# A change to a kernel

A Trainium2 kernel in Tile. Each change is traced through the code before it is run; then its result is given, and at the end why.

## The reference

~~~python
import jax, jax.numpy as jnp
from jax import lax
import numpy as np
D_MODEL = 1024
BATCH = 1
SEQ = 1024
DEPTH = 1
ATT_HEAD_DIM = 64
D_ATT = D_MODEL // 2
N_ATT_HEADS = D_ATT // ATT_HEAD_DIM
D_CONV = D_MODEL // 2
N_CONV_GROUPS = 8
CONV_WIDTH = 31
Q_BLOCK = 128
LN_EPS = 1e-5
GATE_INIT_STD = 0.02
DEEPNORM_ALPHA = (2 * DEPTH) ** 0.25
DEEPNORM_BETA = (8 * DEPTH) ** -0.25
IN_WIDTHS = (D_ATT, D_ATT, D_ATT, D_ATT, D_CONV, D_CONV, D_CONV, D_MODEL, D_MODEL)
D_IN = sum(IN_WIDTHS)
kernel_name = 'stickbreak_conformer_gated_hybrid'
def _split_points():
    pts, acc = [], 0
    for w in IN_WIDTHS[:-1]:
        acc += w
        pts.append(acc)
    return pts
def layer_norm(x, g, b):
    xf = x.astype(jnp.float32)
    mu = jnp.mean(xf, axis=-1, keepdims=True)
    var = jnp.mean(jnp.square(xf - mu), axis=-1, keepdims=True)
    return ((xf - mu) * lax.rsqrt(var + LN_EPS) * g + b).astype(x.dtype)
def stick_breaking_attention(q, k, v):
    S = q.shape[1]
    scale = ATT_HEAD_DIM ** -0.5
    outs = []
    for blk in range(S // Q_BLOCK):
        q0 = blk * Q_BLOCK
        q1 = q0 + Q_BLOCK
        qb = q[:, q0:q1]
        kb = k[:, :q1]
        vb = v[:, :q1]
        z = jnp.einsum('bthd,bshd->bhts', qb, kb).astype(jnp.float32) * scale
        t_pos = q0 + jnp.arange(Q_BLOCK)[:, None]
        s_pos = jnp.arange(q1)[None, :]
        causal = s_pos < t_pos
        log_fail = jnp.where(causal, jax.nn.log_sigmoid(-z), 0.0)
        later = lax.cumsum(log_fail, axis=3, reverse=True) - log_fail
        w = jnp.where(causal, jnp.exp(jax.nn.log_sigmoid(z) + later), 0.0)
        outs.append(jnp.einsum('bhts,bshd->bthd', w.astype(vb.dtype), vb))
    return jnp.concatenate(outs, axis=1)
def causal_depthwise_conv(u, w, b):
    C = u.shape[-1]
    up = jnp.pad(u, ((0, 0), (CONV_WIDTH - 1, 0), (0, 0)))
    out = lax.conv_general_dilated(up, w[:, None, :].astype(u.dtype), window_strides=(1,), padding='VALID',
                                   dimension_numbers=('NWC', 'WIO', 'NWC'), feature_group_count=C)
    return out + b
def hybrid_layer(x, w_in, b_in, conv_w, conv_b, conv_ln_g, conv_ln_b,
                 w_att_proj, w_conv_proj, b_conv_proj, w_out, ln_g, ln_b):
    B, S, _ = x.shape
    u = jnp.einsum('bsd,de->bse', x, w_in) + b_in
    q, k, v, z_att, glu_a, glu_b, z_conv, g_att, g_conv = jnp.split(u, _split_points(), axis=-1)
    heads = lambda t: t.reshape(B, S, N_ATT_HEADS, ATT_HEAD_DIM)
    att = stick_breaking_attention(heads(q), heads(k), heads(v)).reshape(B, S, D_ATT)
    att_branch = jnp.einsum('bsc,cd->bsd', att * jax.nn.silu(z_att), w_att_proj)
    c = glu_a * jax.nn.sigmoid(glu_b)
    c = causal_depthwise_conv(c, conv_w, conv_b)
    c = jax.nn.silu(layer_norm(c, conv_ln_g, conv_ln_b))
    conv_branch = jnp.einsum('bsc,cd->bsd', c * jax.nn.silu(z_conv), w_conv_proj) + b_conv_proj
    merged = jax.nn.sigmoid(g_att) * att_branch + jax.nn.sigmoid(g_conv) * conv_branch
    y = jnp.einsum('bsd,de->bse', merged, w_out)
    return layer_norm(DEEPNORM_ALPHA * x + y, ln_g, ln_b)
def setup_inputs(seed: int = 0) -> dict:
    key = jax.random.key(seed)
    ks = jax.random.split(key, 13)
    L, D = DEPTH, D_MODEL
    nrm = lambda k, shape, s: jax.random.normal(k, shape, jnp.float32) * s
    x = nrm(ks[0], (BATCH, SEQ, D), 1.0)
    col_scale = jnp.ones((D_IN,), jnp.float32).at[2 * D_ATT:3 * D_ATT].set(DEEPNORM_BETA)
    w_in = nrm(ks[1], (L, D, D_IN), D ** -0.5) * col_scale
    b_in = nrm(ks[2], (L, D_IN), GATE_INIT_STD)
    conv_w = nrm(ks[3], (L, CONV_WIDTH, D_CONV), CONV_WIDTH ** -0.5)
    conv_b = nrm(ks[4], (L, D_CONV), GATE_INIT_STD)
    conv_ln_g = 1.0 + nrm(ks[5], (L, D_CONV), GATE_INIT_STD)
    conv_ln_b = nrm(ks[6], (L, D_CONV), GATE_INIT_STD)
    w_att_proj = nrm(ks[7], (L, D_ATT, D), D_ATT ** -0.5 * DEEPNORM_BETA)
    w_conv_proj = nrm(ks[8], (L, D_CONV, D), D_CONV ** -0.5 * DEEPNORM_BETA)
    b_conv_proj = nrm(ks[9], (L, D), GATE_INIT_STD)
    w_out = nrm(ks[10], (L, D, D), D ** -0.5 * DEEPNORM_BETA)
    ln_g = 1.0 + nrm(ks[11], (L, D), GATE_INIT_STD)
    ln_b = nrm(ks[12], (L, D), GATE_INIT_STD)
    return {'x': x, 'w_in': w_in, 'b_in': b_in, 'conv_w': conv_w, 'conv_b': conv_b,
            'conv_ln_g': conv_ln_g, 'conv_ln_b': conv_ln_b, 'w_att_proj': w_att_proj,
            'w_conv_proj': w_conv_proj, 'b_conv_proj': b_conv_proj, 'w_out': w_out,
            'ln_g': ln_g, 'ln_b': ln_b}
def reference(x, w_in, b_in, conv_w, conv_b, conv_ln_g, conv_ln_b,
              w_att_proj, w_conv_proj, b_conv_proj, w_out, ln_g, ln_b):
    for l in range(DEPTH):
        x = hybrid_layer(x, w_in[l], b_in[l], conv_w[l], conv_b[l], conv_ln_g[l], conv_ln_b[l],
                         w_att_proj[l], w_conv_proj[l], b_conv_proj[l], w_out[l], ln_g[l], ln_b[l])
    return x
_first_inputs = setup_inputs
def setup_inputs(seed=0):
    import zlib
    import numpy as np
    out = dict(_first_inputs(seed))
    spreads = {}
    factors = {'b_in': 8.0,
     'conv_b': 8.0,
     'conv_ln_g': 8.0,
     'conv_ln_b': 8.0,
     'b_conv_proj': 8.0,
     'ln_g': 2.829,
     'ln_b': 2.887}
    for name, (base, spread) in spreads.items():
        noise = np.random.default_rng([zlib.crc32(name.encode()), seed]).standard_normal(out[name].shape)
        drawn = base * np.exp(spread * noise) if base else spread * noise
        out[name] = __import__('jax').numpy.asarray(drawn.astype(out[name].dtype))
    for name, factor in factors.items():
        out[name] = (out[name] * factor).astype(out[name].dtype)
    return out
_narrow_inputs = setup_inputs
def setup_inputs(seed=0):
    out = dict(_narrow_inputs(seed))
    wider = {'conv_ln_g': 6.31, 'conv_ln_b': 6.52, 'ln_g': 3.18, 'ln_b': 3.18}
    for name, times in wider.items():
        mean = out[name].mean()
        out[name] = (mean + times * (out[name] - mean)).astype(out[name].dtype)
    return out
_drawn_inputs = setup_inputs
def setup_inputs(seed=0):
    import zlib
    import numpy as np
    out = dict(_drawn_inputs(seed))
    spreads = {}
    factors = {}
    for name, (base, spread) in spreads.items():
        noise = np.random.default_rng([zlib.crc32(name.encode()), seed]).standard_normal(out[name].shape)
        drawn = base * np.exp(spread * noise) if base else spread * noise
        out[name] = __import__('jax').numpy.asarray(drawn.astype(out[name].dtype))
    for name, factor in factors.items():
        out[name] = (out[name] * factor).astype(out[name].dtype)
    return out
~~~

## The kernel

This version passes the check below. Parts that the changes do not touch are left out, as marked.

~~~python
import heapq
from collections import deque
from contextlib import ExitStack
import concourse.bass as bass
import concourse.tile as tile
from concourse import mybir
from concourse._compat import with_exitstack
F32 = mybir.dt.float32
F32R = mybir.dt.float32r
AF = mybir.ActivationFunctionType
ALU = mybir.AluOpType
P = 128
S = 1024
D = 1024
NK = D // P
H = 8
DH = 64
NT = S // P
NC = 4
TAPS = 31
HALF = 512
SCALE = DH ** -0.5
ALPHA = 2.0 ** 0.25
EPS = 1e-5
QK0, ZATT0, GLUB0, GLUA0, ZCONV0, GA0, GC0 = 0, 8, 12, 16, 20, 24, 32
CONVB, LNG, LNB, BCP, CONVW = 40, 44, 48, 52, 60
NVEC = CONVW + NC * TAPS
N_BLK, N_HF, N_RAW, N_SPL = 43, 8, 2, 5
N_F, N_W = 3, 5
N_PAIR = 2
A_LOW, C_LOW, O_LOW = "V", "G", "V"
O_FROM = 2
N_DIRECT = 10
DMA_RING = 4096
N_TAIL = 128
N_WARM = 7
GUARD = 150
W_LAND = 3000
class Timeline:
    FIXED = {"A": (50, 0.834, 145), "V": (70, 1.042, 90), "G": (100, 2.2, 0)}
    def __init__(self):
        self.t = 0.0
        self.free = {"A": 0.0, "V": 0.0, "G": 0.0}
        self.queue = {"A": [], "V": [], "G": []}
        self.events = []
        self.pe = deque()
        self.seq = 0
        self.now = 0.0
    def at(self, when, fn):
        self.seq += 1
        heapq.heappush(self.events, (when, self.seq, fn))
    def cost(self, eng, after, n, per=None, extra=0, late=0):
        fixed, rate, lat = self.FIXED[eng]
        start = max(self.free[eng], after + 70)
        self.free[eng] = start + fixed + extra + (rate if per is None else per) * n
        return self.free[eng] + lat + late
    def spawn(self, gen, when=0.0):
        self.at(when, lambda: self.step(gen, when, True))
    def step(self, gen, now, first=False):
        try:
            w = gen.send(None if first else now)
        except StopIteration:
            return
        if callable(w):
            self.pe.append((w, lambda: self.at(self.t + 165, lambda: self.step(gen, self.t + 165))))
        elif isinstance(w, (int, float)):
            self.at(w, lambda: self.step(gen, w))
        else:
            ops = w if isinstance(w, list) else [w]
            left = [len(ops), now]
            def done(e):
                left[0] -= 1
                left[1] = max(left[1], e)
                if not left[0]:
                    self.step(gen, left[1])
            for o in ops:
                self.seq += 1
                self.queue[o[0]].append((o[1], self.seq, now, o, done))
    def next(self):
        best, what = (self.events[0][0], None) if self.events else (float("inf"), None)
        for eng, q in self.queue.items():
            if q:
                when = max(self.free[eng], min(i[2] for i in q))
                if when < best:
                    best, what = when, eng
        return best, what
    def run(self):
        while True:
            when, eng = self.next()
            if when > self.t:
                return
            self.now = max(self.now, when)
            if eng is None:
                if not self.events:
                    return
                heapq.heappop(self.events)[2]()
                continue
            q = self.queue[eng]
            i = min((i for i in q if i[2] <= when), key=lambda i: i[:2])
            q.remove(i)
            _, _, ready, o, done = i
# ... lines 102 to 104 left out
            self.at(e, lambda done=done, e=e: done(e))
    def skip(self):
        when = self.next()[0]
        assert when < float("inf")
        self.t = max(self.t, when)
        self.run()
    def drain(self):
        while self.next()[0] < float("inf"):
            self.skip()
@with_exitstack
def layer_kernel(ctx: ExitStack, tc, xT, x, wv, wd, wa, wc, wo, vec, bv, lng, lnb, cst, out):
    nc = tc.nc
    ctx.enter_context(tc.manual_schedule())
    const = ctx.enter_context(tc.tile_pool(name="const", bufs=1))
    blkp = ctx.enter_context(tc.tile_pool(name="blkp", bufs=N_BLK))
    hfp = ctx.enter_context(tc.tile_pool(name="hfp", bufs=N_HF))
    wp = ctx.enter_context(tc.tile_pool(name="wp", bufs=N_SPL))
    psp = ctx.enter_context(tc.tile_pool(name="psp", bufs=8, space=bass.MemoryType.PSUM))
    dram = ctx.enter_context(tc.tile_pool(name="dram", bufs=1, space=bass.MemoryType.DRAM))
    tl = Timeline()
    live = {"ps": 0, "hf": 0}
    def blk(name, dt=F32):
        return blkp.tile([P, S], dt, name=name, tag="blk")
    def hf(name, dt=F32):
        live["hf"] += 1
        return hfp.tile([P, HALF], dt, name=name, tag="hf")
    def bank(name):
        live["ps"] += 1
        return psp.tile([P, HALF], F32, name=name, tag="ps")
    def drop(kind, n=1):
        live[kind] -= n
    def f32(ap):
        return ap.bitcast(F32)
    def pe_ns(n):
        return n / 2.4 + 13.3
    def mm3(ps, wh, wl, mh, ml, first, last):
        nc.tensor.matmul(ps, wh, mh, start=first, stop=False)
        nc.tensor.matmul(ps, wh, ml, start=False, stop=False)
        nc.tensor.matmul(ps, wl, mh, start=False, stop=last)
    eyez = const.tile([P, S], F32, name="eyez")
    vecs = const.tile([P, NVEC], F32, name="vecs")
    epsc = const.tile([P, 1], F32, name="epsc")
    ones = const.tile([P, P], F32, name="ones")
    nc.vector.memset(ones, 1.0 / (NC * P))
    ones_r = const.tile([P, P], F32R, name="ones_r")
# ... lines 150 to 152 left out
    def vcol(i, rows=slice(0, P)):
        return vecs[rows, i:i + 1]
    pieces = []
    stat = {"load": 0, "split": 0, "raw": 0, "free": 0, "cap": 1 << 30}
    raw, parts, ready = {}, {}, {}
    def split_weight(wh, wl, r, src, direct, then):
        yield "A", 1, HALF, lambda: nc.scalar.activation(wh, r, AF.Copy)
        if direct == "V":
            e = yield "V", 1, HALF, lambda: nc.vector.tensor_tensor(wl, r, f32(wh), op=ALU.subtract)
        elif direct:
            e = yield "G", 0, HALF, lambda: nc.gpsimd.tensor_tensor(wl, r, f32(wh), op=ALU.subtract)
        else:
            yield "A", 1, HALF, lambda: nc.scalar.activation(wl, r, AF.Copy, scale=-1.0)
            e = yield "G", 0, 0, lambda: nc.gpsimd.dma_start(wl, src, accum_op=ALU.add), {"extra": 430}
            e += W_LAND
        then(e)
    def how(i):
        if i < N_DIRECT:
            return "G"
        j = i - (len(pieces) - 2 * NK)
        return None if j < 0 else A_LOW if j < NK else C_LOW
    def feed(loads=1 << 30):
        while True:
            i = stat["split"]
            if i < stat["load"] and i - stat["free"] < N_SPL:
                wh = wp.tile([P, HALF], F32R, name=f"wh{i}", tag="wh")
                wl = wp.tile([P, HALF], F32R, name=f"wl{i}", tag="wl")
# ... lines 180 to 182 left out
                def then(e, i=i, plain=plain):
                    ready[i] = e
                    stat["raw"] -= plain
                    feed(stat["cap"])
# ... lines 187 to 194 left out
            if i < min(loads, len(pieces)):
# ... lines 196 to 198 left out
                if stat["raw"] < N_RAW:
                    r = wp.tile([P, HALF], F32, name=f"wr{i}", tag="wr", bufs=N_RAW)
# ... lines 201 to 206 left out
    def need(i):
        while i not in ready:
            tl.skip()
        tl.t = max(tl.t, ready[i])
    items = []
    def add_item(srcs, mov, evac, may=lambda: True, nhf=0):
        items.append((len(pieces), len(srcs), mov, evac, may, nhf))
        pieces.extend(srcs)
    dstat = {"item": 0, "in": False}
    n_pairs = [0]
    def run_dense():
        for n_item, (first_piece, npc, mov, evac, may, nhf) in enumerate(items):
            dstat["item"] = n_item
            nk = 4 * npc
            for half in range(2):
# ... lines 222 to 225 left out
                live["hf"] += nhf
                dstat["in"] = True
                for k in range(nk):
                    pi = first_piece + k // 4
                    need(pi)
                    wh, wl = parts[pi]
                    kk = slice((k % 4) * P, (k % 4 + 1) * P)
                    mh, ml = mov(k)
                    mm3(ps, wh[:, kk], wl[:, kk], mh[:, cols], ml[:, cols], k == 0, k == nk - 1)
                    tl.t += 3 * pe_ns(HALF)
                    if half == 1 and k % 4 == 3:
                        parts.pop(pi)
                        stat["free"] += 1
                        feed()
                    if k == nk - 1:
                        evac(half, cols, ps)
                    else:
                        yield
            if n_item == n_pairs[0] - 1:
                yield from run_pairs()
        dstat["item"] = len(items)
        dstat["in"] = False
        yield
    def dense_ok():
        if dstat["in"]:
            return True
        n = dstat["item"]
        return n < len(items) and live["ps"] < 8 and live["hf"] + items[n][5] <= N_HF and items[n][4]()
    xh, xl = [None] * NK, [None] * NK
    x_mov = lambda k: (xh[k], xl[k])
    def wd_src(c):
        return [wd[c, :, 0:HALF], wd[c, :, HALF:2 * HALF]]
    vt = [None] * NT
    vready = [0.0]
    qhh, qll, ks = {}, {}, {}
    qk_ready = [float("inf")] * H
    att = [None] * NC
    heads_done = [0] * NC
    heads_cnt = [0] * H
    cin, cacc = {}, {}
    qk_left = {}
    cc_left = [2 * NC]
    sig = {}
    t1, gate = {}, {}
    za_left = [2] * NC
    ach, acl = [None] * NC, [None] * NC
    cch, ccl = [None] * NC, [None] * NC
    mh_, ml_ = [None] * NK, [None] * NK
    flags = {"att": False, "conv": False, "pairs": False}
    att_split = [0]
    kept = {}
    BIAS = {"late": 90}
    PTR = {"extra": 170}
    def act(u, out, in_, func=AF.Copy, n=HALF, **kw):
        return "A", u, n, (lambda: nc.scalar.activation(out, in_, func, **kw)), (BIAS if "bias" in kw else {})
    def vtt(u, out, a, b, op, n=HALF):
        return "V", u, n, lambda: nc.vector.tensor_tensor(out, a, b, op=op)
    def vstt(u, out, a, s, b, op0, op1, n=HALF, ptr=True):
        return "V", u, n, (lambda: nc.vector.scalar_tensor_tensor(out, a, s, b, op0, op1)), (PTR if ptr else {})
    def ev_qk(h):
        def f(half, cols, ps):
            if half == 0:
                qhh[h], qll[h], ks[h] = (blk(f"{n}{h}", F32R) for n in ("qhh", "qll", "ks"))
                qk_left[h] = [6, 2, 0.0]
            else:
                qk_left[h][1] = 2
            lo, up = slice(0, DH), slice(DH, P)
            a, b, c = qhh[h], qll[h], ks[h]
            left = qk_left[h]
            mine = [2]
            def fin(e):
                left[0] -= 1
                left[2] = max(left[2], e)
                if left[0] == 0:
                    qk_ready[h] = left[2]
            def read(e):
                mine[0] -= 1
                if mine[0] == 0:
                    drop("ps")
            def dup():
                fin((yield act(2, a[up, cols], f32(a[lo, cols]))))
            def q():
                e = yield act(0, a[lo, cols], ps[lo], AF.Identity, bias=vcol(h, lo))
                tl.spawn(dup(), e)
                e = yield vstt(0, b[lo, cols], ps[lo], vcol(h, lo), f32(a[lo, cols]), ALU.add, ALU.subtract)
                read(e)
                fin((yield act(2, b[up, cols], f32(b[lo, cols]))))
            def k():
                yield act(0, c[up, cols], ps[up], AF.Identity, bias=vcol(h, up))
                e = yield vstt(0, c[lo, cols], ps[up], vcol(h, up), f32(c[up, cols]), ALU.add, ALU.subtract)
                read(e)
                fin(e)
            tl.spawn(q(), tl.t + 165)
            tl.spawn(k(), tl.t + 165)
        return f
    def silu_pre(ps, ci, name):
        s = hfp.tile([P, HALF], F32, name="sg" + name, tag="hf")
        yield act(0, s, ps, AF.Sigmoid, bias=vcol(ci))
        yield vstt(0, s, ps, vcol(ci), s, ALU.add, ALU.mult)
        drop("ps")
        return s
    def ev_zatt(p):
        def f(half, cols, ps):
            def g():
                s = yield from silu_pre(ps, ZATT0 + p, f"za{p}{half}")
                a = att[p][:, cols]
                e = yield vtt(1, a, a, s, ALU.mult)
                drop("hf")
                za_left[p] -= 1
                if za_left[p] == 0:
                    keep(("att", p), att[p])
            tl.spawn(g(), tl.t + 165)
        return f
    def keep(key, src, cols=slice(0, S)):
        if key not in kept:
            kept[key] = dram.tile([P, S], F32, name="_".join(map(str, key)), tag="_".join(map(str, key)))
        nc.sync.dma_start(kept[key][:, cols], src)
    def back(key, name):
        t = blk(name)
        nc.sync.dma_start(t, kept[key])
        return t
    def split_att(p):
        a = back(("att", p), f"attb{p}")
        yield tl.now + 3500
        ach[p], acl[p] = blk(f"ach{p}", F32R), blk(f"acl{p}", F32R)
        for half in range(2):
            c = slice(half * HALF, (half + 1) * HALF)
            yield act(0, ach[p][:, c], a[:, c])
            yield vtt(1, acl[p][:, c], a[:, c], f32(ach[p][:, c]), ALU.subtract)
        att_split[0] += 1
    def ev_sig(key, ci, out=None):
        def f(half, cols, ps):
            s = hfp.tile([P, HALF], F32, name=f"sg{ci}{half}", tag="hf") if out is None else out(half, cols)
            sig[key, half] = s
            def g():
                yield act(0, s, ps, AF.Sigmoid, bias=vcol(ci))
                drop("ps")
            tl.spawn(g(), tl.t + 165)
        return f
    def ev_glua(i):
        def f(half, cols, ps):
            if half == 0:
                cin[i] = blk(f"cin{i}")
            s = sig.pop(("b", half))
            def g():
                yield vstt(0, cin[i][:, cols], ps, vcol(GLUA0 + i), s, ALU.add, ALU.mult)
                drop("ps")
                drop("hf")
                if half == 1:
                    conv_wait.append(i)
                    start_conv()
            tl.spawn(g(), tl.t + 165)
        return f
    def ev_a(d):
        def f(half, cols, ps):
            if half == 1 and d + 3 < NK:
                gate["ga", d + 3] = back(("c", GA0 + d + 3), f"ga{d + 3}")
            t1[d] = t = gate["ga", d]
            def g():
                yield vtt(0, t[:, cols], ps, t[:, cols], ALU.mult)
                drop("ps")
            tl.spawn(g(), tl.t + 165)
        return f
    def split_half(dh, dl, src):
        yield act(2, dh, src)
        yield vtt(1, dl, src, f32(dh), ALU.subtract)
        drop("hf")
    def make_cc(i):
        z = back(("c", ZCONV0 + i), f"zs{i}")
        yield tl.now + 3500
        cch[i], ccl[i] = blk(f"cch{i}", F32R), blk(f"ccl{i}", F32R)
        a = cacc[i]
        for half in range(2):
            c = slice(half * HALF, (half + 1) * HALF)
            yield vtt(1, a[:, c], a[:, c], z[:, c], ALU.mult)
            yield act(2, cch[i][:, c], a[:, c])
            yield vtt(1, ccl[i][:, c], a[:, c], f32(cch[i][:, c]), ALU.subtract)
            cc_left[0] -= 1
    def start_cc():
        if flags["conv"] and flags["pairs"]:
            for i in range(NC):
                tl.spawn(make_cc(i), tl.now)
    def ev_c(d):
        def f(half, cols, ps):
            if half == 0:
                mh_[d], ml_[d] = blk(f"mh{d}", F32R), blk(f"ml{d}", F32R)
            if half == 1 and d + 3 < NK:
                gate["gc", d + 3] = back(("c", GC0 + d + 3), f"gc{d + 3}")
            def g():
                t = hfp.tile([P, HALF], F32, name=f"tc{d}{half}", tag="hf")
                yield vstt(0, t, ps, vcol(BCP + d), gate["gc", d][:, cols], ALU.add, ALU.mult)
                drop("ps")
                yield vtt(1, t, t, t1[d][:, cols], ALU.add)
                yield from split_half(mh_[d][:, cols], ml_[d][:, cols], t)
            tl.spawn(g(), tl.t + 165)
        return f
    conv_wait = deque()
    conv_stat = {"on": 0, "done": 0}
    def start_conv():
        while conv_wait and conv_stat["on"] < 2:
            conv_stat["on"] += 1
            tl.spawn(conv_block(conv_wait.popleft()), tl.t)
    def conv_block(i):
        c, a = cin[i], blk(f"cacc{i}")
        cacc[i] = a
        w = lambda sh: vcol(CONVW + i * TAPS + TAPS - 1 - sh)
        yield "V", 9, S, lambda: nc.vector.tensor_scalar(a, c, w(0), vcol(CONVB + i), op0=ALU.mult,
                                                         op1=ALU.add), {"per": 0.521}
        for sh in range(1, TAPS):
            yield vstt(9, a[:, sh:], c[:, :S - sh], w(sh), a[:, sh:], ALU.mult, ALU.add, S - sh, ptr=False)
        conv_stat["on"] -= 1
        conv_stat["done"] += 1
        start_conv()
        if conv_stat["done"] == NC:
            tl.spawn(conv_norm(), tl.t)
    def conv_norm():
        hs = [slice(0, HALF), slice(HALF, S)]
        s = blk("lnsum")
        yield vtt(1, s, cacc[0], cacc[1], ALU.add, S)
        for i in (2, 3):
            yield vtt(1, s, s, cacc[i], ALU.add, S)
        def two_parts(src, name):
            h, l = blk(name + "h", F32R), blk(name + "l", F32R)
            yield act(0, h, src, n=S)
            yield vtt(1, l, src, f32(h), ALU.subtract, S)
            return h, l
        def total(h, l, name):
            r = [bank(name) for _ in hs]
            for ps, c in zip(r, hs):
                nc.tensor.matmul(ps, ones_r, h[:, c], start=True, stop=False)
                nc.tensor.matmul(ps, ones_r, l[:, c], start=False, stop=True)
                tl.t += 2 * pe_ns(HALF)
            return r
# ... lines 459 to 461 left out
        mps = list(got)
        yield [vtt(0, cacc[i][:, c], cacc[i][:, c], ps, ALU.subtract) for i in range(NC) for ps, c in zip(mps, hs)]
        drop("ps", 2)
        q = None
        for i in range(NC):
            qi = blk(f"lnq{i}")
            yield act(0, qi, cacc[i], AF.Square, n=S)
            if i:
                yield vtt(1, q, q, qi, ALU.add, S)
# ... lines 471 to 476 left out
        sd, r = blk("lnsd"), blk("lnr")
        yield [act(0, sd[:, c], ps, AF.Sqrt, bias=epsc[:, 0:1]) for ps, c in zip(vps, hs)]
        yield "V", 1, S, lambda: nc.vector.reciprocal(r, sd), {"per": 6.2}
        yield vtt(1, sd, r, r, ALU.mult, S)
# ... lines 481 to 485 left out
        def finish(i):
            a, g = cacc[i], blk(f"lng{i}")
            yield vtt(1, a, a, r, ALU.mult, S)
            yield act(0, g, a, AF.Sigmoid, n=S, bias=vcol(LNB + i), scale=vcol(LNG + i))
            yield "V", 1, S, lambda: nc.vector.tensor_scalar(a, a, vcol(LNG + i), vcol(LNB + i), op0=ALU.mult,
                                                             op1=ALU.add), {"per": 0.521}
# ... lines 492 to 501 left out
    def z_chunks(b):
        n = P * (b + 1)
        if n <= HALF:
            return [(0, max(n, 256))]
        c = {640: 256, 768: 384, 896: 512, 1024: 512}[n]
        return [(c, n), (0, c)]
    class Unit:
        def __init__(self, h, m):
            self.h, self.m = h, m
            self.nslots = 1 if m < 2 else 2
            self.z = deque((tb, c) for tb in range(2) for c in z_chunks(2 * m + tb))
            self.t = deque(range(m, -1, -1))
            self.ps = None
            self.ready = [None, None]
            self.left = [len(z_chunks(2 * m + tb)) for tb in range(2)]
    slots = {"f": 0, "w": 0}
    def alloc_unit(u):
# ... lines 519 to 528 left out
        for tb in range(2):
            last = P * (2 * u.m + tb + 1) - 1
            nc.gpsimd.memset(u.w[tb][:, last:last + 1], 0.0)
            tl.cost("G", tl.t, 0)
    def emit_z(u):
# ... lines 534 to 545 left out
        def g():
            yield act(0, f[:, c0:c1], ps[:, :c1 - c0], AF.Sigmoid, n=c1 - c0, scale=-SCALE)
            yield act(0, w[:, c0:c2], ps[:, :c2 - c0], AF.Sigmoid, n=c1 - c0, scale=SCALE)
            drop("ps")
            u.left[tb] -= 1
# ... lines 551 to 555 left out
            u.ready[tb] = yield vtt(1, w[:, 0:n - 1], w[:, 0:n - 1], f[:, 1:n], ALU.mult, n)
            if u.nslots == 2 or u.ready[1 - tb] is not None:
                slots["f"] -= 1
        tl.spawn(g(), tl.t + 165)
    def emit_t(u):
# ... lines 561 to 573 left out
        def g():
            yield act(0, wh[:, :nv], ps[:, :nv], n=nv)
            rec[0] = yield vtt(0, wl[:, :nv], ps[:, :nv], f32(wh[:, :nv]), ALU.subtract, nv)
            drop("ps")
        tl.spawn(g(), tl.t + 165)
        return rec
    def emit_pv(u, i, wh, wl):
# ... lines 581 to 583 left out
        for jj in range(2):
            j = 2 * i + jj
            st = vt[j][:, h * P:(h + 1) * P]
            n = P if i == m and jj == 1 else 2 * P
            for wt in (wh, wl):
                nc.tensor.matmul(u.ps[:, 0:n], st, wt[:, jj * 256:jj * 256 + n],
                                 start=(i == m and jj == 0 and wt is wh),
                                 stop=(i == 0 and jj == 1 and wt is wl))
                tl.t += max(109, pe_ns(n))
        drop("hf", 2)
        if i == 0:
# ... lines 595 to 601 left out
            def g():
                yield act(0, tmp[0:DH, 0:256], u.ps[DH:P, 0:256], n=256)
                yield vtt(0, dst, two(u.ps[0:DH, 0:256]), two(tmp[0:DH, 0:256]), ALU.add, 256)
                drop("ps")
# ... lines 606 to 615 left out
    class Attention:
        def __init__(self):
            self.wait = deque(Unit(h, m) for h, m in units)
            self.cur = None
            self.zd = deque()
            self.pvq = deque()
        def step(self):
            now = tl.t
            if self.pvq and self.pvq[0][0] is not None and self.pvq[0][0] <= now - GUARD and \
                    (self.pvq[0][1].ps is not None or live["ps"] < 7):
                emit_pv(*self.pvq.popleft()[1:])
                return True
            if self.zd and live["hf"] <= N_HF - 2 and live["ps"] < 7:
                u = self.zd[0]
                if all(r is not None and r <= now - GUARD for r in u.ready):
                    self.pvq.append(emit_t(u))
                    if not u.t:
                        self.zd.popleft()
                        slots["w"] -= u.nslots
                    return True
            if self.cur is None and self.wait:
                u = self.wait[0]
                if qk_ready[u.h] <= now and slots["w"] + u.nslots <= N_W and slots["f"] + u.nslots <= N_F:
                    self.cur = self.wait.popleft()
                    alloc_unit(u)
            if self.cur is not None and live["ps"] < 6:
                emit_z(self.cur)
                if not self.cur.z:
                    self.zd.append(self.cur)
                    self.cur = None
                return True
            return False
    pairs = [(c, c + 1) for c in (*range(GA0, GA0 + NK, 2), *range(GC0, GC0 + NK, 2), *range(ZCONV0, ZCONV0 + NC, 2))]
    OPERAND = {"P1": "A11", "P2": "A12", "P3": "S4", "P4": "A22", "P5": "S1", "P6": "S2", "P7": "S3"}
    pair_order = [(q, n) for n in range(len(pairs)) for q in ("P1", "P2", "P5", "P6", "P7", "P4", "P3")]
    t12, t34 = {}, {}
    source, split_done = {}, {}
    pstat = {"next": 0, "live": 0, "max": N_PAIR - 1}
    lo_, hi_ = slice(0, HALF), slice(HALF, S)
    def make_t(k):
        ra, rb = blk(f"ra{k}"), blk(f"rb{k}")
        nc.sync.dma_start(ra, xT[k])
        nc.sync.dma_start(rb, xT[k + NK // 2])
        yield tl.now + 4500
        a, b = blk(f"ta{k}"), blk(f"tb{k}")
        yield vtt(1, a[:, lo_], ra[:, hi_], ra[:, lo_], ALU.subtract)
        yield vtt(1, b[:, lo_], rb[:, hi_], ra[:, hi_], ALU.subtract)
        yield vtt(1, a[:, hi_], rb[:, hi_], a[:, lo_], ALU.subtract)
        yield vtt(1, b[:, hi_], rb[:, lo_], a[:, hi_], ALU.subtract)
        for t, r, name in ((t12, a, "ta"), (t34, b, "tb")):
            h, l = blk(f"{name}h{k}", F32R), blk(f"{name}l{k}", F32R)
            yield act(1, h, r, n=S)
            yield vtt(1, l, r, f32(h), ALU.subtract, S)
            t[k] = (h, l)
        if k + 2 < NK // 2:
            tl.spawn(make_t(k + 2), tl.now)
        else:
            pstat["max"] = N_PAIR
            next_pair()
    def next_pair():
        while pstat["live"] < pstat["max"] and pstat["next"] < len(pairs):
            tl.spawn(make_s(pstat["next"]), tl.now)
            pstat["next"] += 1
            pstat["live"] += 1
    def make_s(n):
        c0, c1 = pairs[n]
        ra, rb = blk(f"rc{c0}"), blk(f"rc{c1}")
        nc.sync.dma_start(ra, wd[c0])
        nc.sync.dma_start(rb, wd[c1])
        while live["hf"] >= N_HF:
            yield tl.now + 200
        s = hf(f"s{n}")
        yield tl.now + 4500
        have = source[n] = {"A11": ra[:, lo_], "A12": ra[:, hi_], "A22": rb[:, hi_]}
        done = split_done[n] = set()
        yield vtt(1, s, rb[:, lo_], rb[:, hi_], ALU.add)
        have["S1"] = s
        yield vtt(1, rb[:, lo_], ra[:, lo_], rb[:, lo_], ALU.subtract)
        have["S3"] = rb[:, lo_]
        while "S1" not in done:
            yield tl.now + 100
        yield vtt(1, s, s, ra[:, lo_], ALU.subtract)
        have["S2"] = s
        while "S2" not in done:
            yield tl.now + 100
        yield vtt(1, s, ra[:, hi_], s, ALU.subtract)
        have["S4"] = s
        while len(done) < 7:
            yield tl.now + 100
        drop("hf")
        pstat["live"] -= 1
        next_pair()
    def split_operand(wh, wl, n, name, then):
        while n not in source or name not in source[n]:
            yield tl.now + 100
        src = source[n][name]
        yield act(1, wh, src)
        if name[0] == "A":
            yield act(1, wl, src, scale=-1.0)
            dsrc = wd[pairs[n][name[1] == "2"]][:, (int(name[2]) - 1) * HALF:int(name[2]) * HALF]
            e = yield "G", 0, 0, lambda: nc.gpsimd.dma_start(wl, dsrc, accum_op=ALU.add), {"extra": 430}
            e += W_LAND
        else:
            e = yield vtt(1, wl, src, f32(wh), ALU.subtract)
        split_done[n].add(name)
        then(e)
    def get_hf(name, got):
        while live["hf"] >= N_HF:
            yield tl.now + 100
        got.append(hf(name))
    def gate_out(t, c, half):
        cols = slice(half * HALF, (half + 1) * HALF)
        if ZCONV0 <= c < ZCONV0 + NC:
            got = []
            yield from get_hf(f"zg{c}{half}", got)
            yield act(2, got[0], t, AF.Sigmoid, bias=vcol(c))
            yield vstt(1, t, t, vcol(c), got[0], ALU.add, ALU.mult, ptr=False)
            drop("hf")
        else:
            yield act(2, t, t, AF.Sigmoid, bias=vcol(c))
        keep(("c", c), t, cols)
        yield tl.now + 3000
        drop("hf")
    def pair_out(n, pp):
        c0, c1 = pairs[n]
        got = []
        def there(q):
            while q not in pp or pp[q][1] > tl.now:
                yield tl.now + 100
        def add(out, q, b, last=True):
            yield from there(q)
            yield vtt(0, out, pp[q][0], b, ALU.add)
            if last:
                drop("ps")
        yield from there("P1")
        yield from get_hf(f"u{n}", got)
        u = got[-1]
        yield act(0, u, pp["P1"][0])
        drop("ps")
        yield from there("P2")
        yield from get_hf(f"c11_{n}", got)
        yield from add(got[-1], "P2", u)
        tl.spawn(gate_out(got[-1], c0, 0), tl.now)
        yield from add(u, "P6", u)
        yield from get_hf(f"c12_{n}", got)
        t = got[-1]
        yield from add(t, "P5", u, False)
        yield from add(u, "P7", u)
        yield from get_hf(f"c22_{n}", got)
        yield from add(got[-1], "P5", u)
        tl.spawn(gate_out(got[-1], c1, 1), tl.now)
        yield from add(u, "P4", u)
        tl.spawn(gate_out(u, c1, 0), tl.now)
        yield from add(t, "P3", t)
        tl.spawn(gate_out(t, c0, 1), tl.now)
    def run_pairs():
        dstat["in"] = True
        first = stat["free"]
        xs = lambda k, c: (xh[k][:, c], xl[k][:, c])
        ts = lambda t, k, c: (t[k][0][:, c], t[k][1][:, c])
        NH = NK // 2
        mov = {"P1": lambda k: xs(k, lo_), "P2": lambda k: xs(k + NH, lo_), "P3": lambda k: xs(k + NH, hi_),
               "P4": lambda k: ts(t34, k, hi_), "P5": lambda k: ts(t12, k, lo_), "P6": lambda k: ts(t12, k, hi_),
               "P7": lambda k: ts(t34, k, lo_)}
        pp = [{} for _ in pairs]
        att_at = {"P2": (0,), "P6": (1, 2, 3)}
        for j, (name, n) in enumerate(pair_order):
            if name == "P1":
                tl.spawn(pair_out(n, pp[n]), tl.t)
            while live["ps"] >= 8:
                tl.skip()
            ps = bank("sps")
            pi = first + j
            need(pi)
            wh, wl = parts.pop(pi)
            for k in range(NH):
                kk = slice(k * P, (k + 1) * P)
                mh, ml = mov[name](k)
                mm3(ps, wh[:, kk], wl[:, kk], mh, ml, k == 0, k == NH - 1)
                tl.t += 3 * pe_ns(HALF)
                if k == NH - 1:
                    stat["free"] += 1
                    feed()
                    pp[n][name] = (ps, tl.t + 165)
                    if n == len(pairs) - 1 and name in att_at:
                        for p in att_at[name]:
                            tl.spawn(split_att(p), tl.t)
                yield
        flags["pairs"] = True
        for d in range(3):
            gate["ga", d] = back(("c", GA0 + d), f"ga{d}")
        start_cc()
    for k in range(NK):
        pieces.append(wv[k])
    qk_item = lambda h: add_item(wd_src(QK0 + h), x_mov, ev_qk(h), lambda: h < 2 or heads_z_done(h - 2))
    zatt_item = lambda p: add_item(wd_src(ZATT0 + p), x_mov, ev_zatt(p), lambda: heads_done[p] == 2, 1)
    def glu_item(i, may=lambda: True):
        add_item(wd_src(GLUB0 + i), x_mov, ev_sig("b", GLUB0 + i), may, 1)
        add_item(wd_src(GLUA0 + i), x_mov, ev_glua(i), may)
    def heads_z_done(h):
        return not any(u.h <= h for u in at.wait) and (at.cur is None or at.cur.h > h)
    qk_item(0)
    qk_item(1)
    glu_item(0)
    qk_item(2)
    qk_item(3)
    glu_item(1)
    zatt_item(0)
    qk_item(4)
    qk_item(5)
    zatt_item(1)
    qk_item(6)
    qk_item(7)
    zatt_item(2)
    att_done = lambda: flags["att"]
    glu_item(2, lambda: heads_z_done(H - 1))
    zatt_item(3)
    glu_item(3, att_done)
    n_pairs[0] = len(items)
    for name, n in pair_order:
        pieces.append((n, OPERAND[name]))
    for d in range(NK):
        add_item([wa[d]], lambda k: (ach[k], acl[k]), ev_a(d), lambda: att_split[0] == NC)
    n_c = len(items)
    for d in range(NK):
        add_item([wc[d]], lambda k: (cch[k], ccl[k]), ev_c(d), lambda: cc_left[0] == 0, 1)
    xr = {}
    def load_x(k, step=HALF):
        xr[k] = blk(f"xr{k}")
        for c in range(0, S, step):
            nc.sync.dma_start(xr[k][:, c:c + step], xT[k][:, c:c + step])
# ... lines 847 to 855 left out
    tl.t = 3000.0
    feed()
    for k in range(NK):
# ... lines 859 to 867 left out
        for c0 in range(0, S, step):
            c = slice(c0, c0 + step)
            nc.vector.tensor_copy(xh[k][:, c], r[:, c])
            nc.vector.tensor_tensor(xl[k][:, c], r[:, c], f32(xh[k][:, c]), op=ALU.subtract)
        need(k)
        wh, wl = parts.pop(k)
        order = [(tb, j) for tb in range(NT) for j in range(3)] if k else \
            [(tb, j) for j in (0, 2, 1) for tb in range(NT)]
        for tb, j in order:
            tt = slice(tb * P, (tb + 1) * P)
            a, b = ((xh, wh), (xh, wl), (xl, wh))[j]
            nc.tensor.matmul(vps[tb], a[k][:, tt], b, start=k == 0 and j == 0, stop=k == NK - 1 and j == 2)
        tl.t += 24 * pe_ns(HALF)
        stat["free"] += 1
        feed()
    tl.free["V"] = tl.t - 4000
    def ev_v(tb):
        while live["hf"] >= N_HF:
            yield tl.now + 100
        t = hf(f"vraw{tb}")
# ... lines 888 to 892 left out
        yield "A", 0, HALF, lambda: nc.scalar.activation(v3[:, :, 0:DH], t3, AF.Copy)
        yield "V", 1, HALF, lambda: nc.vector.tensor_tensor(v3[:, :, DH:P], t3, f32(v3[:, :, 0:DH]), op=ALU.subtract)
        drop("hf")
        v_left[0] -= 1
# ... lines 897 to 906 left out
    def wo_stream():
        for i in range(2 * NK):
            d, c = i // 2, slice((i % 2) * HALF, (i % 2 + 1) * HALF)
            src = wo[d * P:(d + 1) * P, c]
            while live["hf"] > 5:
                yield tl.now + 300
            r = hf(f"wor{i}")
            nc.sync.dma_start(r, src)
            yield tl.now + 3000
            if i % 2 == 0:
                woh[d], wol[d] = blk(f"woh{d}", F32R), blk(f"wol{d}", F32R)
            tl.spawn(wo_split(i, r, woh[d][:, c], wol[d][:, c], src), tl.now)
    def wo_split(i, r, wh, wl, src):
        yield from split_weight(wh, wl, r, src, O_LOW, lambda e: wo_there.add(i))
        drop("hf")
    wo_on = False
    while dstat["item"] < len(items):
        tl.run()
        if tl.pe and live["ps"] <= 6:
            fn, then = tl.pe.popleft()
            fn()
            then()
        elif not flags["att"] and at.step():
            pass
        elif dense_ok():
            next(dense)
            if dstat["item"] >= n_pairs[0] + O_FROM and not wo_on:
                wo_on = True
                tl.spawn(wo_stream(), tl.t)
            if dstat["item"] >= n_c - 1 and ("gc", 0) not in gate:
                for d in range(3):
                    gate["gc", d] = back(("c", GC0 + d), f"gc{d}")
        else:
            tl.skip()
    gt, bt = blk("gt"), blk("bt")
    nc.sync.dma_start(gt, lng.partition_broadcast(P))
    nc.sync.dma_start(bt, lnb.partition_broadcast(P))
    def half_gain():
        yield "V", 1, S, lambda: nc.vector.tensor_scalar(gt, gt, -0.5, None, op0=ALU.mult), {"per": 0.521}
    tl.spawn(half_gain(), tl.t + 12000)
    xrow, stats, left = {}, {}, {}
    def load_row(tb):
        xrow[tb] = blk(f"xrow{tb}")
        nc.sync.dma_start(xrow[tb], x[tb * P:(tb + 1) * P, :])
    def cuts(tb):
        return [0, HALF, HALF + 256, D] if tb == NT - 1 else [0, HALF, D]
    def small(tb):
        nb = len(cuts(tb)) - 1
        st = stats[tb]
        return st[:, 0:6 * nb].rearrange("p (n s) -> p n s", n=nb), \
            [st[:, a:b] for a, b in ((32, 34), (35, 36), (36, 37), (37, 38), (38, 39), (39, 40))]
    def add_rows(tb, n, ps):
        if tb not in stats:
            stats[tb] = hf(f"st{tb}")
            left[tb] = len(cuts(tb)) - 1
# ... lines 962 to 967 left out
        left[tb] -= 1
        if left[tb] == 0 and tb < NT - 1:
            tl.spawn(norm(tb), tl.now)
    def norm(tb):
# ... lines 972 to 975 left out
        yield [("A", 0, 1, lambda: nc.scalar.activation(sd, mv[:, 1:2], AF.Sqrt, bias=epsc[:, 0:1]), BIAS),
               ("V", 2, 1, lambda: nc.vector.tensor_scalar(ve, mv[:, 1:2], EPS, None, op0=ALU.add)),
               vstt(3, r, r, mv[:, 0:1], gt, ALU.subtract, ALU.mult, S)]
        yield "V", 1, 1, lambda: nc.vector.reciprocal(rs, sd)
        yield vstt(1, tm, rs, rs, ve, ALU.mult, ALU.mult, 1)
# ... lines 981 to 988 left out
    for d in range(NK):
        while not {2 * d, 2 * d + 1} <= wo_there:
            tl.skip()
        for tb in range(first):
            for n in range(2):
                tt, c = slice(tb * P, (tb + 1) * P), slice(n * HALF, (n + 1) * HALF)
                if d == 0:
                    while live["ps"] >= 8:
                        tl.skip()
                    yps[tb, n] = bank("yps")
                mm3(yps[tb, n], mh_[d][:, tt], ml_[d][:, tt], woh[d][:, c], wol[d][:, c], d == 0, d == NK - 1)
# ... lines 1000 to 1003 left out
    for tb in range(first, NT):
        load_row(tb)
        tt = slice(tb * P, (tb + 1) * P)
        for n in range(len(cuts(tb)) - 1):
            c = slice(cuts(tb)[n], cuts(tb)[n + 1])
            w = c.stop - c.start
            while live["ps"] >= 8:
                tl.skip()
            ps = bank("yps")[:, 0:w]
            for d in range(NK):
# ... lines 1014 to 1024 left out
    def center(c):
        nc.vector.scalar_tensor_tensor(r[:, c], r[:, c], mv[:, 0:1], gt[:, c], ALU.subtract, ALU.mult)
    def scale(c):
        nc.vector.scalar_tensor_tensor(r[:, c], r[:, c], tm, bt[:, c], ALU.mult, ALU.add)
        nc.sync.dma_start(out[tt, c], r[:, c])
# ... lines 1030 to 1035 left out
    nc.vector.scalar_tensor_tensor(tm, tm, -3.0, rs, ALU.add, ALU.mult)
    scale(cs[0])
    c = slice(0, N_TAIL)
    u = blk("tail")
    nc.scalar.activation(r[:, c], r[:, c], AF.Identity, bias=ng)
    nc.scalar.activation(r[:, c], r[:, c], AF.Copy, scale=tm)
    nc.gpsimd.tensor_tensor(u[:, c], r[:, c], gt[:, c], op=ALU.mult)
    nc.gpsimd.tensor_tensor(u[:, c], u[:, c], bt[:, c], op=ALU.add)
    nc.scalar.dma_start(out[tt, c], u[:, c])
    center(cs[1])
    scale(cs[1])
def kernel(x, w_in, b_in, conv_w, conv_b, conv_ln_g, conv_ln_b, w_att_proj, w_conv_proj, b_conv_proj,
           w_out, ln_g, ln_b):
# ... lines 1049 to 1066 left out
    host = {
        "xT": x.T.reshape(NK, P, S),
        "x": x,
        "wv": w_in[:, 1024:1536].reshape(NK, P, 512),
        "wd": chunks(w_in[:, order.reshape(-1)]),
        "wa": chunks(g(w_att_proj)),
        "wc": chunks(g(w_conv_proj)),
# ... lines 1074 to 1082 left out
    for name, a in host.items():
        a = np.ascontiguousarray(a)
        arrays[name] = a
        args.append(nc.dram_tensor(name, a.shape, mybir.dt.from_np(a.dtype), kind="ExternalInput").ap())
    args.append(nc.dram_tensor("out_0_dram", (S, D), F32, kind="ExternalOutput").ap())
# ... lines 1088 to 1092 left out
~~~

## The check

Each version is built for the chip and then run in the instruction-level simulator with its race detector on. The run must end, and the outputs must be finite and agree with the reference within bounds. A version can fail by a data race, a semaphore race, a deadlock, NaN or inf, wrong values, a read of memory that it has not written, or a refusal by the build. The simulator fills memory that was never written with NaN and refuses most reads of bytes that still belong to an earlier tile. Tile gives a tile its slot at its first write; tiles of one tag take their slots in the order in which the code first writes them, while other ready work may be reordered; a deadlock over slots is found when the kernel is built.

## Change 1, to the kernel above

~~~diff
--- before.py
+++ after.py
@@ -28,6 +28,7 @@
 N_BLK, N_HF, N_RAW, N_SPL = 43, 8, 2, 5
 N_F, N_W = 3, 5
 N_PAIR = 2
+DMA_LOW = ("A11", "A12", "A22", "S3", "S4")
 A_LOW, C_LOW, O_LOW = "V", "G", "V"
 O_FROM = 2
 N_DIRECT = 10
@@ -665,7 +666,9 @@
         for t, r, name in ((t12, a, "ta"), (t34, b, "tb")):
             h, l = blk(f"{name}h{k}", F32R), blk(f"{name}l{k}", F32R)
             yield act(1, h, r, n=S)
-            yield vtt(1, l, r, f32(h), ALU.subtract, S)
+            yield act(1, l, r, n=S, scale=-1.0)
+            e = yield "G", 0, 0, lambda: nc.gpsimd.dma_start(l, r, accum_op=ALU.add), {"extra": 430}
+            yield e + 2 * W_LAND
             t[k] = (h, l)
         if k + 2 < NK // 2:
             tl.spawn(make_t(k + 2), tl.now)
@@ -710,9 +713,11 @@
             yield tl.now + 100
         src = source[n][name]
         yield act(1, wh, src)
-        if name[0] == "A":
+        if name in DMA_LOW:
             yield act(1, wl, src, scale=-1.0)
-            dsrc = wd[pairs[n][name[1] == "2"]][:, (int(name[2]) - 1) * HALF:int(name[2]) * HALF]
+            dsrc = src
+            if name[0] == "A":
+                dsrc = wd[pairs[n][name[1] == "2"]][:, (int(name[2]) - 1) * HALF:int(name[2]) * HALF]
             e = yield "G", 0, 0, lambda: nc.gpsimd.dma_start(wl, dsrc, accum_op=ALU.add), {"extra": 430}
             e += W_LAND
         else:
@@ -790,6 +795,8 @@
             wh, wl = parts.pop(pi)
             for k in range(NH):
                 kk = slice(k * P, (k + 1) * P)
+                while name in ("P4", "P5", "P6", "P7") and (k not in t12 or k not in t34):
+                    tl.skip()
                 mh, ml = mov[name](k)
                 mm3(ps, wh[:, kk], wl[:, kk], mh, ml, k == 0, k == NH - 1)
                 tl.t += 3 * pe_ns(HALF)
~~~

### Trace

1. The hunks, in order.
- Hunk 1: new constant `DMA_LOW`, adding "S3" and "S4" to the three "A" names.
- Hunk 2, `make_t`: the VectorE subtract into `l` becomes a ScalarE write `l = -r` plus a GpSimd accumulate DMA from `r` into `l`, then a modelled delay of `2 * W_LAND`. It touches "blk" tiles `a`, `b`, `h`, `l`, each [128, 1024], and moves the timing of `t12`, `t34`, `pstat["max"]`.
- Hunk 3, `split_operand`: S3 and S4 take the DMA path with `dsrc = src`, an SBUF source. S3 is `rb[:, lo_]` (tag "blk"), S4 is `s` (tag "hf"); destination `wl` (tag "wl").
- Hunk 4, `run_pairs`: a build-time wait until `t12[k]` and `t34[k]` exist. It emits no instruction.

2. Value of the low part. With rnd the rounding applied on a write to F32R: `h = rnd(r)`. `act(1, l, r, n=S, scale=-1.0)` uses the default `AF.Copy` and gives `rnd(-r)`, which is `-h` for a sign-symmetric rounding. The DMA adds `r`, so `l = r - h`, the value of the removed `vtt`. For S3 and S4 the same holds with `src`. ScalarE writes every byte of `l` and `wl` before the accumulate reads them, so no unwritten byte is read.

3. Legality. The Trainium skill, "DMA: Bandwidth & Descriptors", states that accumulate and cast during a DMA belong to the GpSimd queue, and that a float32r destination always counts as a cast. Both new DMAs are `nc.gpsimd.dma_start`. Source and destination are SBUF tiles, not PSUM. Shapes match: [128, 1024] to [128, 1024] in `make_t`, [128, 512] to [128, 512] in `split_operand`, with contiguous rows of 4096 B and 2048 B. The same page gives 2048 elements as the largest count for the adding unit; rows are 1024 and 512. What `DMA_RING = 4096` bounds is set in `kernel`, which is partly left out. Whether an SBUF source is restricted for an accumulate the Trainium skill does not say; this stays a small open point.

4. Ordering around `l`. That page warns that an accumulate reads its destination and writes it later, so any access beside it needs the completion semaphore. The printed code holds no manual semaphore; Tile derives waits from tile accesses in trace order. Trace order for `l`: the `yield act(...)` resumes only after its lambda has been emitted, then the DMA lambda, then `t[k] = (h, l)` after `yield e + 2 * W_LAND`. The matmuls reach `l` only through `mov[name](k)`, which needs `t[k]`. Write, accumulate, read are therefore traced in that order, and `W_LAND` only shapes the schedule. The source `r` (`a` or `b`) has no writer after the four `vtt` lines, and `b[:, hi_]` reads `a[:, hi_]` before the split loop starts.

5. Can an S3 or S4 source be overwritten under its DMA? In `make_s`, `s` is written three times: S1, then S2 after `"S1" in done`, then S4 after `"S2" in done`. S1 and S2 are not in `DMA_LOW` and keep the `vtt`. `have["S4"] = s` follows the last write of `s`; `have["S3"]` follows the only engine write of `rb[:, lo_]`. Neither source is written again within its tile. `split_done[n].add(name)` runs after the DMA lambda, so `while len(done) < 7` holds `drop("hf")` until the read of `s` is traced. The next tile in that slot waits for the release of `s`, which depends on all its accessors, the DMA among them. For its data the DMA itself waits on ScalarE's earlier write of `wl` and VectorE's earlier write of `s`, both traced before, so this wait points backward and forms no cycle.

6. Does the split order stall? Per pair the order is A11, A12, S1, S2, S3, A22, S4, with `N_SPL` = 5 in flight. S4 needs S2 done, S2 needs S1 done, all earlier pieces. S3 and S4 become ready 3000 ns later in the model, and `need(pi)` skips until then. `then(e)` receives `e + W_LAND` on the new path as on the "A" path. For "S3", `name[0] == "A"` is false, so the `wd` index is not evaluated.

7. The new wait. `NH` = 4. `make_t(k)` spawns `make_t(k + 2)` for k = 0, 1; k = 2, 3 set `pstat["max"] = 2`. The first spawns are left out. First use is P5 of pair 0, j = 2, k = 0. `tl.skip()` asserts a pending event; an unfinished `make_t` always has one (its delay or a queued op), and it waits on neither `live["ps"]` nor `live["hf"]`. For k = 3 the loop ends once `make_t(3)` stores `t34[3]`. From pair 1 to pair 9 the condition is false at once. The bank "sps" held meanwhile blocks nothing that `make_t` uses.

8. Slots of "blk", 43, with no `live` counter. No tile is added: `make_t` still takes ra, rb, a, b and four split tiles. Lifetimes shift. Each `make_t` grows by two times (about 900 ns of ScalarE, 530 ns of issue, 6000 ns delay) less two `vtt` of about 1200 ns, near 13 us; two rounds give near 25 us. Does the peak rise? `a` now ends at its DMA, `b` stays pending through the first 6000 ns delay; ra ends at the second `vtt` and rb at the fourth, as before. The allocations of `bh`, `bl`, round two and the second `make_s` pair all come later. Later first writes meet a pool in which attention tiles have had more time to die, and `pstat["max"]` still lets two pairs be open at once only after a last-round `make_t`. The end state, 16 split tiles plus 16 `xh`/`xl` plus 4 pair tiles = 36, is unchanged; the conv tiles on top depend on left-out lines, so the full total cannot be formed. `split_att` and `make_cc` allocate near the end of ten pairs, far from this shift, though `conv_norm` may overlap differently.

9. Neighbours. GpSimd gains 8 DMAs in `make_t` and 20 in `split_operand`; each waits on ScalarE and VectorE work traced earlier. ScalarE gains Copy activations. The removed `vtt` lines carried the wait for `h` written before `l`; the new `l` does not read `h`, and the matmuls take their own dependency on `h`. VectorE loses work and gains no new operand.

10. Weighing. No fault is certain from the printed lines. Possible ones, in order: a slot deadlock on "blk" at build from the shifted schedule (step 8, direction mostly favourable), then a refusal of the SBUF-source accumulate (step 3). The riskiest new access is the DMA read of `s` for S4; it is closed by `have["S4"] = s` following the last write and by `while len(done) < 7` before `drop("hf")`. The forecast is a pass.

Verdict before the run: it passes the check (chance of passing: 77 in 100).

### Result

The version produced NaN or inf.

~~~text
NonfiniteError: c_22_5613 has 65536 nan elements, 50%
~~~

## Trying a fix

Tensor `c_22` is the DRAM tile of `keep(("c", 22), ...)`, the zconv gate that `make_cc(2)` fetches. Its 65536 NaN elements are 128 x 512, one column half. In pair 9, (22, 23), `P3` comes last, and half 1 of chunk 22 is stored only after `add(t, "P3", t)` and the activations of `gate_out`. `run_pairs` however sets `flags["pairs"]` and calls `start_cc()` right after tracing the last matmul. If `flags["conv"]` is already set, `back` is traced before that store and gets no dependency on it. The change moved VectorE subtracts to DMA and added waits in the pairs, so the convolution likely now ends first; its flag is set in left-out lines. A repair must order `back` behind both stores. `make_cc` is the place, since it serves either flag order. The `ga` and `gc` fetches concern earlier pairs, whose PSUM banks had to be reused.

~~~diff
--- before.py
+++ after.py
@@ -276,4 +276,5 @@
     att_split = [0]
     kept = {}
+    stored = set()
     BIAS = {"late": 90}
     PTR = {"extra": 170}
@@ -342,4 +343,5 @@
             kept[key] = dram.tile([P, S], F32, name="_".join(map(str, key)), tag="_".join(map(str, key)))
         nc.sync.dma_start(kept[key][:, cols], src)
+        stored.add((key, cols.start))
     def back(key, name):
         t = blk(name)
@@ -393,5 +395,8 @@
         drop("hf")
     def make_cc(i):
-        z = back(("c", ZCONV0 + i), f"zs{i}")
+        key = ("c", ZCONV0 + i)
+        while not {(key, 0), (key, HALF)} <= stored:
+            yield tl.now + 100
+        z = back(key, f"zs{i}")
         yield tl.now + 3500
         cch[i], ccl[i] = blk(f"cch{i}", F32R), blk(f"ccl{i}", F32R)
~~~

Each `make_cc` now traces its fetch only after both half stores are traced, so Tile sees writes before the read of all 1024 columns. The wait holds no "blk" or "hf" tile, and `gate_out` needs nothing from `make_cc`, so no cycle forms. The remaining risk is the shifted order of "blk" first writes near the `zs`, `cch` and `ccl` tiles against 43 slots, or a fault hidden so far. A pass is expected. Chance of passing: 83 in 100.

The patched version passed the check.

The run confirms that no NaN is left once `make_cc` waits for both halves; the patched version was not run on a chip. The patch cures the fault and keeps every line of the change. It gives up only a fetch ahead of its stores. Reused banks show for `ga` and `gc` that the sums were read, not that `keep` was traced: those `back` calls have no such guard and could take the same test.

## Why change 1 failed

The rule comes from the code: `back` must be traced after every `keep` call of its key (two for a "c" key), since Tile's dependencies follow trace order. The same unguarded lines stand in the passing kernel, likely protected by timing alone, with the conv branch finishing later (that order was not printed, and the flag's setter is left out). The change takes 28 subtracts off VectorE, where the conv taps wait at urgency 9. A chip would be harmed too: the load would copy stale DRAM into `zs2`, which multiplies `cacc[2]`.

The trace in hindsight. Step 8 dismissed the place: "`split_att` and `make_cc` allocate near the end of ten pairs, far from this shift". It weighed the retiming for slots alone; no step checked `back` against `keep`. Step 9 noted "VectorE loses work" without following it to `conv_block` and `flags["conv"]`.

The printed code showed the gap: `make_cc` opened with an unguarded `back`, and the ZCONV pairs stand last in `pairs`. What the printed lines left open was whether `flags["conv"]` could be set before the last stores were traced. Fewer VectorE subtracts and a later `t12` and `t34` both make it more likely that `flags["conv"]` is set first, which is certain to trace `back` too early.

The counts hold on recount (about 12.7 us per `make_t`, 8 and 20 DMAs). The two faults ranked in step 10, a "blk" deadlock and a refused SBUF-source accumulate, did not occur: the patched version keeps those lines and passes.

To carry over. When a change moves work between engines or adds modelled delays in a kernel whose trace order comes from a build-time timeline, list each read gated only by flags or delays, such as a reload of a spilled DRAM tile, and check that every write of its bytes is traced first whichever flag is set last.
